# A change to a kernel

A Trainium2 kernel in Tile. Each change is traced through the code before it is run; then its result is given, and at the end why.

## The inputs

From the reference program:

~~~python
D_MODEL = 1024
BATCH = 1
SEQ = 1024
DEPTH = 1
DEC_BATCH = 8
DEC_SEQ = 8
PAST_LEN = 8192
PAGE_SIZE = 128
HEAD_DIM = 64
D_MIX = D_MODEL
D_A = D_MIX // 2
A_GROUPS = D_A // HEAD_DIM
CHUNK = 128
N_HEADS = (D_MIX - D_A) // HEAD_DIM
D_B = N_HEADS * HEAD_DIM
N_KV = 2
GQA = N_HEADS // N_KV
KV_COLS = N_KV * HEAD_DIM
CMP_BLOCK = 32
CMP_STRIDE = 16
CMP_RATIO = CMP_BLOCK // CMP_STRIDE
CMP_HIDDEN = 128
SLC_BLOCK = 64
TOP_N = 16
WINDOW = 512
ROPE_THETA = 10000.0
EPS = 1e-6
Q_BLOCK = 64
WIN_QBLOCK = 128
SCALE = HEAD_DIM ** -0.5
NEG = -1e30
FORCE = 1e9
D_IN = 3 * D_A + D_B + 6 * KV_COLS + 3 * N_HEADS + D_B
kernel_name = 'hymba_gmlp_nsa_decode_step'
_drawn_inputs = setup_inputs
def setup_inputs(seed: int = 0) -> dict:
    key = jax.random.key(seed)
    ks = jax.random.split(key, 17)
    n_pages = PAST_LEN // PAGE_SIZE
    n_used = DEC_BATCH * n_pages
    n_phys = n_used + max(1, n_used // 4)
    win_buf = min(WINDOW, PAST_LEN)
    def nrm(k, shape, scale):
        return jax.random.normal(k, shape, jnp.float32) * scale
    perm = jax.random.permutation(ks[4], n_phys)
    return {
        'x_prompt': nrm(ks[0], (BATCH, SEQ, D_MODEL), 1.0),
        'x_sample': nrm(ks[1], (DEC_BATCH, DEC_SEQ, D_MODEL), 1.0),
        'cache_kv': nrm(ks[2], (DEPTH, n_phys, PAGE_SIZE, 4, N_KV, HEAD_DIM), 1.0),
        'state_win': nrm(ks[3], (DEPTH, DEC_BATCH, win_buf, 2, N_KV, HEAD_DIM), 1.0),
        'page_table': perm[:n_used].reshape(DEC_BATCH, n_pages).astype(jnp.int32),
        'norm_g': 1.0 + nrm(ks[5], (DEPTH, D_MODEL), 0.02),
        'w_in': nrm(ks[6], (DEPTH, D_MODEL, D_IN), D_MODEL ** -0.5),
        'ln_g': 1.0 + nrm(ks[7], (DEPTH, D_A), 0.02),
        'ln_b': nrm(ks[8], (DEPTH, D_A), 0.02),
        'w_s': nrm(ks[9], (DEPTH, A_GROUPS, CHUNK, CHUNK), CHUNK ** -0.5),
        'b_s': 1.0 + nrm(ks[10], (DEPTH, A_GROUPS, CHUNK), 0.1),
        'cmp_pos': nrm(ks[11], (DEPTH, 2, CMP_BLOCK, HEAD_DIM), 0.1),
        'w_cmp1': nrm(ks[12], (DEPTH, 2, CMP_BLOCK * HEAD_DIM, CMP_HIDDEN), (CMP_BLOCK * HEAD_DIM) ** -0.5),
        'b_cmp1': nrm(ks[13], (DEPTH, 2, CMP_HIDDEN), 0.02),
        'w_cmp2': nrm(ks[14], (DEPTH, 2, CMP_HIDDEN, HEAD_DIM), CMP_HIDDEN ** -0.5),
        'w_out': nrm(ks[15], (DEPTH, D_MIX, D_MODEL), D_MIX ** -0.5),
        'final_g': 1.0 + nrm(ks[16], (D_MODEL,), 0.02),
    }
def setup_inputs(seed=0):
    import zlib
    import numpy as np
    out = dict(_drawn_inputs(seed))
    spreads = {}
    factors = {'cache_kv': 4.104,
     'ln_g': 2.831,
     'ln_b': 2.957,
     'cmp_pos': 5.563,
     'b_cmp1': 8.0,
     'final_g': 2.854}
    for name, (base, spread) in spreads.items():
        noise = np.random.default_rng([zlib.crc32(name.encode()), seed]).standard_normal(out[name].shape)
        drawn = base * np.exp(spread * noise) if base else spread * noise
        out[name] = __import__('jax').numpy.asarray(drawn.astype(out[name].dtype))
    for name, factor in factors.items():
        out[name] = (out[name] * factor).astype(out[name].dtype)
    return out
~~~

## The kernel

This version passes the check below. Parts that the changes do not touch are left out, as marked.

~~~python
from contextlib import ExitStack
import numpy as np
import concourse.bass as bass
import concourse.tile as tile
from concourse import mybir
from concourse.masks import make_identity
from concourse._compat import with_exitstack
F32 = mybir.dt.float32
F32R = mybir.dt.float32r
BF16 = mybir.dt.bfloat16
I32 = mybir.dt.int32
AF = mybir.ActivationFunctionType
ALU = mybir.AluOpType
AX = mybir.AxisListType
PSUM = bass.MemoryType.PSUM
DRAM = bass.MemoryType.DRAM
P = 128
SEQ = 1024
NS = 64
NB = 8
TD = 8
T = NS + SEQ
NT = 9
DM = 1024
KC = DM // P
DA = 512
HD = 64
PAST = 8192
EPS = 1e-6
NEG = -1e30
SCALE = 0.125
C_U, C_V, C_ZA, C_Q, C_KV, C_G, C_ZB = 0, 512, 1024, 1536, 2048, 2816, 2840
D_IN = 3352
TGRP = [(0, 364), (364, 362), (726, 362)]
def tok_cols(t):
    return (0, NS) if t == 0 else (NS + P * (t - 1), P)
@with_exitstack
# ... lines 38 to 44 left out
):
    nc = tc.nc
    V, A, G, TE, SY = nc.vector, nc.scalar, nc.gpsimd, nc.tensor, nc.sync
    def pool(es, name, bufs=1, space=None, side=None):
        kw = {} if space is None else {"space": space}
        if side is not None:
            kw["side"] = side
        if space is not DRAM:
            kw["reuse_waits"] = "tile"
        return es.enter_context(tc.tile_pool(name=name, bufs=bufs, **kw))
# ... lines 55 to 59 left out
    q_scr = dram.tile([2, SEQ, 512], F32, name="q_scr")
    b_scr = dram.tile([P, 4, T], F32, name="b_scr")
    kcv_scr = dram.tile([SEQ, 256], F32, name="kcv_scr")
    k_scr = dram.tile([SEQ, 256], F32, name="k_scr")
    a_scr = dram.tile([P, 4, T], F32, name="a_scr")
    g_scr = dram.tile([NS, 24], F32, name="g_scr")
    cp = pool(ctx, "cp")
    ident = cp.tile([P, P], F32, name="ident")
    make_identity(nc, ident)
    identb = cp.tile([P, P], BF16, name="identb")
    V.tensor_copy(identb, ident)
    pers = pool(ctx, "pers")
    vn = pers.tile([P, NT, 256], F32, name="vn")
    gates = pers.tile([P, NT, 24], F32, name="gates")
    V.memset(gates[:, 0, :], 0.0)
    qs_nat = pers.tile([P, 2, 512], F32, name="qs_nat")
    idx = pers.tile([P, 4, P], I32, name="idx")
    pgt = pers.tile([NB, 64], I32, name="pgt")
    SY.dma_start(pgt, page_table)
    idx3 = pers.tile([P, 64, 3], I32, name="idx3")
    gs = pers.tile([P, 4, 3], F32, name="gs")
    ks_nat = pers.tile([NS, 256], F32, name="ks_nat")
    with ExitStack() as es:
# ... lines 83 to 87 left out
        ptmp = pool(es, "ptmp", 2)
        psA = pool(es, "psA", 4, PSUM)
        psT = pool(es, "psT", 2, PSUM)
        xh = pxT.tile([P, KC, T], F32R, name="xh")
        xl = pxT.tile([P, KC, T], F32R, name="xl")
        def rstd_of(ms, scale=1.0):
            a, b, c = (ptmp.tile([P, NT], F32, name=f"rs{i}", tag=f"rs{i}", bufs=4)[:, :ms.shape[1]] for i in range(3))
            V.tensor_scalar(a, ms, scale, EPS, op0=ALU.mult, op1=ALU.add)
            V.reciprocal(b, a)
            A.activation(c, b, AF.Sqrt)
            V.tensor_tensor(b, c, c, op=ALU.mult)
            V.tensor_tensor(b, b, a, op=ALU.mult)
            V.tensor_scalar(b, b, -0.5, 1.5, op0=ALU.mult, op1=ALU.add)
            V.tensor_tensor(c, c, b, op=ALU.mult)
            return c
        def load_w(c0, n, perm=None, low=(V, V)):
            pw = pws[0]
            pws.reverse()
            wh = pw.tile([P, KC, 280], F32R, name="wh", tag="wh")
            wl = pw.tile([P, KC, 280], F32R, name="wl", tag="wl")
            for half in range(2):
                raw = praw.tile([P, 4, 280], F32, name="wraw", tag="wraw")
                src = w_in[0, half * 512:(half + 1) * 512, :]
                if perm is None:
                    SY.dma_start(raw[:, :, :n], src[:, c0:c0 + n].rearrange("(k p) n -> p k n", p=P))
                else:
                    for i, (cc, w) in enumerate(perm):
                        SY.dma_start(raw[:, :, i * w:(i + 1) * w],
                                     src[:, cc:cc + w].rearrange("(k p) n -> p k n", p=P))
                ks = slice(half * 4, half * 4 + 4)
                A.copy(wh[:, ks, :n], raw[:, :, :n])
                low[half].tensor_tensor(wl[:, ks, :n], raw[:, :, :n], wh[:, ks, :n].bitcast(F32), op=ALU.subtract)
            return wh, wl
        with ExitStack() as es2:
            px = pool(es2, "px", 2)
            gB = px.tile([P, DM], F32, name="gB", bufs=1)
            ss = px.tile([P, NT], F32, name="ss", bufs=1)
            V.memset(ss, 1.0)
            for group in ((1,), (2, 3), (4, 5, 6), (7, 8), (0,)):
                xts = []
                for t in group:
                    n = tok_cols(t)[1]
                    xt = px.tile([P, DM], F32, name="xt", tag="xt", bufs=4)
                    SY.dma_start(xt[:n], x_sample.rearrange("b t d -> (b t) d") if t == 0
                                 else x_prompt[0, (t - 1) * P:t * P, :])
                    if t == 1:
                        SY.dma_start(gB, norm_g[0:1, :].to_broadcast([P, DM]))
                        w_kv0 = load_w(C_KV, 256, low=(V, V))
                    sq = px.tile([P, DM], BF16, name="sq", tag="sq", bufs=1)
                    A.activation(sq[:n], xt[:n], AF.Square, accum_out=ss[:n, t:t + 1])
                    xts.append(xt)
                lo, hi = min(group), max(group) + 1
                r = rstd_of(ss[:, lo:hi], 1.0 / DM)
                for t, xt in zip(group, xts):
                    c0, n = tok_cols(t)
                    xn = px.tile([P, DM], F32, name="xn", tag="xn", bufs=3)
                    V.scalar_tensor_tensor(xn[:n], xt[:n], r[:n, t - lo:t - lo + 1], gB[:n], op0=ALU.mult, op1=ALU.mult)
                    for k4 in range(2):
                        pt = psT.tile([P, 4, P], F32, name="pt", tag="pt")
                        for k in range(4):
                            TE.transpose(pt[:, k, :n], xn[:n, (k4 * 4 + k) * P:(k4 * 4 + k + 1) * P], ident[:n, :n])
                        ksl = slice(k4 * 4, k4 * 4 + 4)
                        A.copy(xh[:, ksl, c0:c0 + n], pt[:, :, :n])
                        V.tensor_tensor(xl[:, ksl, c0:c0 + n], pt[:, :, :n], xh[:, ksl, c0:c0 + n].bitcast(F32),
                                        op=ALU.subtract)
            onb = px.tile([P, 9], F32, name="onb", bufs=1)
            SY.dma_start(onb, c_gather)
            ptb = px.tile([P, P, 4], I32, name="ptb", tag="sq", bufs=1)
            SY.dma_start(ptb.rearrange("p a b -> p (a b)"),
                         page_table.rearrange("(o b) n -> o (b n)", o=1).to_broadcast([P, NB * 64]))
            ptf = px.tile([P, P, 4], F32, name="ptf", bufs=1)
            V.tensor_copy(ptf, ptb)
            pg = px.tile([P, P], F32, name="pg", bufs=1)
            V.tensor_scalar(pg, ptf[:, :, 0], onb[:, 0:1], None, op0=ALU.mult)
            for i in range(1, 4):
                V.scalar_tensor_tensor(pg, ptf[:, :, i], onb[:, i:i + 1], pg, op0=ALU.mult, op1=ALU.add)
            for m, c in ((0, 3), (1, 6), (2, 7)):
                V.tensor_scalar(idx3[:, :, m].rearrange("p (a e) -> p a e", e=16),
                                ptf.rearrange("p (a b e) i -> p a b e i", b=2, e=16)[:, :, c // 4, :, c % 4],
                                256.0, onb[:, 8:9], op0=ALU.mult, op1=ALU.add)
            for j in range(4):
                V.tensor_scalar(idx[:, j, :], pg, 256.0, onb[:, 4 + j:5 + j], op0=ALU.mult, op1=ALU.add)
        late = pool(es, "late")
        v_sb = late.tile([P, NT, 512], F32, name="v_sb")
        aT = pk1.tile([P, 4, T], F32, name="aT")
        cosB = late.tile([P, NT, 64], F32, name="cosB")
        sinB = late.tile([P, NT, 64], F32, name="sinB")
# ... lines 175 to 178 left out
        lngB = late.tile([P, 512], F32, name="lngB")
        lnbB = late.tile([P, 512], F32, name="lnbB")
        SY.dma_start(lngB, ln_g[0:1, :].to_broadcast([P, 512]))
        SY.dma_start(lnbB, ln_b[0:1, :].to_broadcast([P, 512]))
        tril = late.tile([P, P], F32, name="tril")
        SY.dma_start(tril, c_tril)
        blk = late.tile([NS, NS], F32, name="blk")
        SY.dma_start(blk, c_blk)
        bsB = late.tile([P, 4, P], F32, name="bsB")
        for g in range(8):
            SY.dma_start(bsB[(g % 2) * 64:(g % 2) * 64 + 64, g // 2, :], b_s[0, g:g + 1, :].to_broadcast([64, P]))
        def proj_tok(w, n, evac):
            wh, wl = w
            for t in (1, 2, 3, 4, 5, 6, 7, 8, 0):
                c0, m = tok_cols(t)
                acc = psA.tile([P, 512], F32, name="acc", tag="acc")
                i = 0
                for k in range(KC):
                    for xx, ww in ((xh, wh), (xh, wl), (xl, wh)):
                        TE.matmul(acc[:, :n], xx[:, k, c0:c0 + P], ww[:, k, :n], start=(i == 0), stop=(i == 3 * KC - 1))
                        i += 1
                evac(t, m, acc)
        def proj_col(w, nblk, evac):
            wh, wl = w
            for cb in range(nblk):
                for t0, n in TGRP:
                    acc = psA.tile([P, 512], F32, name="acc", tag="acc")
                    i = 0
                    for k in range(KC):
                        for ww, xx in ((wh, xh), (wh, xl), (wl, xh)):
                            TE.matmul(acc[:, :n], ww[:, k, cb * P:(cb + 1) * P], xx[:, k, t0:t0 + n],
                                      start=(i == 0), stop=(i == 3 * KC - 1))
                            i += 1
                    evac(cb, t0, n, acc)
        def ev_v(half):
            def f(t, m, acc):
                A.activation(v_sb[:m, t, half * 256:half * 256 + 256], acc[:m, :256], AF.Gelu_apprx_tanh)
            return f
        wsT = late.tile([P, 8, P], F32, name="wsT")
        wsn = ptmp.tile([P, 8, P], F32, name="wsn", tag="wsn", bufs=1)
        SY.dma_start(wsn, w_s[0].rearrange("g t s -> t g s"))
        for g4 in range(2):
            pt = psT.tile([P, 4, P], F32, name="pt", tag="pt")
            for g in range(4):
                TE.transpose(pt[:, g, :], wsn[:, g4 * 4 + g, :], ident)
            V.tensor_tensor(wsT[:, g4 * 4:g4 * 4 + 4, :], pt, tril.unsqueeze(1).to_broadcast([P, 4, P]), op=ALU.mult)
        rep = late.tile([TD, NS], F32, name="rep")
        V.tensor_copy(rep.rearrange("s (b j) -> s b j", j=TD), ident[:TD, None, :TD].to_broadcast([TD, NB, TD]))
        pr = psT.tile([P, 512], F32, name="pr", tag="pt")
        w88 = late.tile([TD, 8, TD], F32, name="w88")
        V.tensor_copy(w88, wsT[:TD, :, :TD])
        TE.matmul(pr[:NS, :64], rep, w88.rearrange("s g t -> s (g t)"), start=True, stop=True)
        wbd = late.tile([NS, 8, NS], F32, name="wbd")
# ... lines 232 to 235 left out
        def ln_mix(t):
            c0, n = tok_cols(t)
            vt = v_sb[:n, t, :]
            V.tensor_scalar(vt, vt, mv[:n, t, 0:1], ln_r[t][:n], op0=ALU.subtract, op1=ALU.mult)
            G.tensor_tensor(vt, vt, lngB[:n], op=ALU.mult)
            G.tensor_tensor(vt, vt, lnbB[:n], op=ALU.add)
            if t == 0:
                SY.dma_start(new_v_s.rearrange("l b t c -> (l b t) c"), vt)
            pm = psT.tile([P, 4, P], F32, name="pm", tag="pt")
            for g in range(8):
                h0 = (g % 2) * 64
                TE.matmul(pm[h0:h0 + 64, g // 2, :n], v_sb[:n, t, g * 64:(g + 1) * 64],
                          wbd[:, g, :] if t == 0 else wsT[:, g, :], start=True, stop=True)
            if t == 0:
                for gp in range(4):
                    V.tensor_tensor(aT[:, gp, 0:NS].rearrange("p (b t) -> p b t", t=TD),
                                    pm[:, gp, :NS].rearrange("p (b t) -> p b t", t=TD),
                                    bsB[:, gp, None, :TD].to_broadcast([P, NB, TD]), op=ALU.add)
            else:
                V.tensor_tensor(aT[:, :, c0:c0 + n], pm, bsB, op=ALU.add)
        def rope(dst, src, t, n, nh):
            c = cosB[:n, t, None, :].to_broadcast([n, nh, 64])
            s1 = sinB[:n, t, None, 0:32].to_broadcast([n, nh, 32])
            s2 = sinB[:n, t, None, 32:64].to_broadcast([n, nh, 32])
            r1 = ptmp.tile([P, 4, 64], F32, name="r1", tag="r1")[:n, :nh]
            r2 = ptmp.tile([P, 4, 64], F32, name="r2", tag="r2")[:n, :nh]
            G.tensor_tensor(r1, src, c, op=ALU.mult)
            G.tensor_tensor(r2[:, :, 0:32], src[:, :, 32:64], s1, op=ALU.mult)
            G.tensor_tensor(r2[:, :, 32:64], src[:, :, 0:32], s2, op=ALU.mult)
            G.tensor_tensor(dst, r1, r2, op=ALU.add)
        def ev_kcv(t, m, acc):
            s = ptmp.tile([P, 256], F32, name="kcv", tag="kcv")
            A.copy(s[:m], acc[:m, :256])
            if t == 0:
                SY.dma_start(kvs[:, 0:256], s[:m])
            else:
                SY.dma_start(kvp[(t - 1) * P:t * P, 0:256], s)
                SY.dma_start(kcv_scr[(t - 1) * P:t * P, :], s)
        def ev_kv(br):
            def f(t, m, acc):
                s = ptmp.tile([P, 128], F32, name="kraw", tag="kraw")
                o = ptmp.tile([P, 256], F32, name="krot", tag="krot")
                A.copy(s[:m], acc[:m, 0:128])
                A.copy(vn[:m, t, br * 128:br * 128 + 128], acc[:m, 128:256])
                kd = ks_nat[:, br * 128:br * 128 + 128] if t == 0 else o[:m, 0:128]
                rope(kd.rearrange("p (h d) -> p h d", d=64), s[:m].rearrange("p (h d) -> p h d", d=64), t, m, 2)
                V_ = vn[:m, t, br * 128:br * 128 + 128]
                if t == 0:
                    if br == 0:
                        SY.dma_start(kvs[:, 256:384], kd)
                        SY.dma_start(kvs[:, 384:512], V_)
                    else:
                        for b in range(NB):
                            SY.dma_start(wins[b, 504:512, 0:128], ks_nat[b * TD:(b + 1) * TD, 128:256])
                            SY.dma_start(wins[b, 504:512, 128:256], vn[b * TD:(b + 1) * TD, 0, 128:256])
                else:
                    r0 = (t - 1) * P
                    SY.dma_start(k_scr[r0:r0 + P, br * 128:br * 128 + 128], kd)
                    if br == 0:
                        SY.dma_start(kvp[r0:r0 + P, 256:384], kd)
                        SY.dma_start(kvp[r0:r0 + P, 384:512], V_)
                    elif r0 >= 512:
                        SY.dma_start(winp[r0 - 512:r0 - 512 + P, 0:128], kd)
                        SY.dma_start(winp[r0 - 512:r0 - 512 + P, 128:256], V_)
                if br == 1:
                    A.copy(gates[:m, t, :], acc[:m, 256:280])
            return f
        w_v0 = load_w(C_V, 256)
        proj_tok(w_kv0, 256, ev_kcv)
        w_v1 = load_w(C_V + 256, 256)
        proj_tok(w_v0, 256, ev_v(0))
        w_kv1 = load_w(C_KV + 256, 256)
        proj_tok(w_v1, 256, ev_v(1))
        mv = late.tile([P, NT, 2], F32, name="mv")
        G.memset(mv, 1.0)
        ln_r = {}
        for g_ in ((1, 2, 3, 4, 5, 6, 7, 8), (0,)):
            for t in g_:
                n = tok_cols(t)[1]
                st = ptmp.tile([P, 6], F32, name="st", tag="st")
                V.bn_stats(st[:n], v_sb[:n, t, :])
                V.bn_aggr(mv[:n, t], st[:n])
            lo = min(g_)
            r = rstd_of(mv[:, lo:max(g_) + 1, 1])
            for t in g_:
                ln_r[t] = r[:, t - lo:t - lo + 1]
            for t in g_:
                ln_mix(t)
        w_kv2 = load_w(C_KV + 512, 280)
        proj_tok(w_kv1, 256, ev_kv(0))
        w_q0 = load_w(C_Q, 256)
        proj_tok(w_kv2, 280, ev_kv(1))
        def ev_q(h):
            def f(t, m, acc):
                src = acc[:m, :256].rearrange("p (g d) -> p g d", d=64)
                if t == 0:
                    raw = qs_nat[:NS, 0].rearrange("p (g h d) -> p g h d", h=2, d=64)[:, :, h, :]
                    A.mul(raw, src, SCALE)
                    rope(qs_nat[:NS, 1].rearrange("p (g h d) -> p g h d", h=2, d=64)[:, :, h, :], raw, t, m, 4)
                else:
                    s = ptmp.tile([P, 4, 64], F32, name="qraw", tag="qraw")
                    A.mul(s[:m], src, SCALE)
                    r = ptmp.tile([P, 4, 64], F32, name="qrot", tag="qrot")
                    rope(r, s, t, m, 4)
                    for i, x in ((0, s), (1, r)):
                        SY.dma_start(q_scr[i, (t - 1) * P:t * P, :]
                                     .rearrange("p (g h d) -> p g h d", h=2, d=64)[:, :, h, :], x)
            return f
        w_q1 = load_w(C_Q + 256, 256)
        proj_tok(w_q0, 256, ev_q(0))
        A.activation(gates, gates, AF.Sigmoid)
        SY.dma_start(g_scr, gates[:NS, 0, :])
        for p_ in range(4):
            for b2 in range(2):
                b = 2 * p_ + b2
                SY.dma_start(gs[b2 * 64:b2 * 64 + 64, p_, :],
                             g_scr[b * TD:(b + 1) * TD, :].rearrange("t (a k) -> a t k", k=3))
        w_u0 = load_w(C_U, 256)
        proj_tok(w_q1, 256, ev_q(1))
        def ev_u(i, fn):
            def f(cb, t0, n, acc):
                s = puz.tile([P, 364], F32, name="uz", tag="uz", bufs=3)
                A.activation(s[:, :n], acc[:, :n], fn)
                a = aT[:, 2 * i + cb, t0:t0 + n]
                G.tensor_tensor(a, a, s[:, :n], op=ALU.mult)
            return f
# ... lines 362 to 370 left out
        def ev_zb(i):
            def f(cb, t0, n, acc):
                s = puz.tile([P, 364], F32, name="uz", tag="uz", bufs=3)
                A.activation(s[:, :n], acc[:, :n], AF.Silu)
                SY.dma_start(b_scr[:, 2 * i + cb, t0:t0 + n], s[:, :n])
            return f
# ... lines 377 to 380 left out
    ocmp = pers2.tile([P, 4, 64], F32, name="ocmp")
    qb = pers2.tile([P, 2, NB, 64], F32, name="qb")
# ... lines 383 to 387 left out
    knT = pers2.tile([P, 2, NS], F32, name="knT")
    part_w = pers2.tile([P, 4, 2, 64], F32, name="part_w")
    st_w = pers2.tile([P, 4, 3, 2], F32, name="st_w")
    def keys_T(kv_t, kt):
        pk = psP.tile([P, 4, P], F32, name="pk3", tag="p")
        for i in range(4):
            TE.transpose(pk[:, i, :], kv_t[:, i, 0:P], ident)
        A.copy(kt, pk.rearrange("p a t -> p (a t)"))
        return kt
    def probs_T(Pt, n, pT):
        m = Pt.shape[1] // n
        pp_ = psP.tile([P, 4, P], F32, name="pp3", tag="p")
        for i in range(m):
            TE.transpose(pp_[:n, i, :], Pt[:, i * n:i * n + n], ident)
        V.tensor_copy(pT[:n, :m], pp_[:n, :m])
        return [pT[:n, i, :] for i in range(m)]
    def weighted(o, pTs, vals, first, last):
        for i, pT in enumerate(pTs):
            for r in range(4):
                TE.matmul(o[r * 32:r * 32 + 32, :], pT[:, r * 32:r * 32 + 32],
                          vals[r // 2][i][:, (r % 2) * 64:(r % 2) * 64 + 64],
                          start=(first and i == 0), stop=(last and i == len(pTs) - 1), tile_position=(0, r * 32))
    with ExitStack() as es:
# ... lines 411 to 418 left out
        c2r = pool(es, "c2r", side="right")
        causb = c2.tile([P, 2, P], BF16, name="causb")
        cmask = c2.tile([P, 8, 64], F32, name="cmask")
        def load_masks():
            causf = pt2.tile([P, 2, P], F32, name="causf", tag="G0", bufs=1)
            SY.dma_start(causf, c_caus.rearrange("i q k -> q i k"))
            V.tensor_copy(causb, causf)
            SY.dma_start(cmask, c_cmask.rearrange("(t q) m -> q t m", q=P))
        imp = c2.tile([P, 512], F32, name="imp")
        sumg = c2.tile([P, 32], F32, name="sumg")
        expm = c2.tile([P, P], F32, name="expm")
        z8 = c2.tile([P, 8], F32R, name="z8")
        zf = c2.tile([P, 8], F32, name="zf")
# ... lines 432 to 436 left out
        pet = c2a.tile([P, 32], F32, name="pet")
        SY.dma_start(pet, cmp_pos[0].rearrange("k s (b d) -> (k s b) d", d=32))
        b1 = c2a.tile([P, 2], F32, name="b1")
        SY.dma_start(b1, b_cmp1[0].rearrange("k x -> x k"))
        pp = psP.tile([P, 512], F32, name="pp", tag="p")
        TE.transpose(pp[:32, :P], pet, ident)
        pe = c2a.tile([P, 4, 8], F32, name="pe")
        for q in range(4):
            V.tensor_copy(pe[32 * q:32 * q + 32], pp[:32, :P].rearrange("p (kr q c) -> p kr q c", q=4, c=8)[:, :, q, :])
        w2 = c2a.tile([P, 2, 64], F32, name="w2")
        SY.dma_start(w2, w_cmp2[0].rearrange("k x d -> x k d"))
        pU = c2a.tile([P, 2, 4, 4, 67], F32, name="pU", tag="kT")
# ... lines 449 to 454 left out
        for j2 in range(2):
            R = c2r.tile([P, 2, 2, 256], F32, name="Rp", tag="w1raw")
# ... lines 457 to 465 left out
        w1h = c2w.tile([P, 4, 8, P], F32R, name="w1h")
        w1l = c2w.tile([P, 4, 8, P], F32R, name="w1l")
        pacc = psP.tile([P, 2, 2, 66], F32, name="pacc", tag="p")
        for kr in range(4):
            kv_, r_ = divmod(kr, 2)
            raw = c2r.tile([P, 8, P], F32, name="w1raw", tag="w1raw")
# ... lines 472 to 475 left out
            A.copy(w1h[:, kr], raw)
            V.tensor_tensor(w1l[:, kr], raw, w1h[:, kr].bitcast(F32), op=ALU.subtract)
            for c in range(8):
                TE.matmul(pacc[:, kv_], raw[:, c, :],
                          pU[:, kv_, c // 2].rearrange("p (h b) n -> p h b n", b=2)[:, :, c % 2, r_:r_ + 66],
                          start=(r_ == 0 and c == 0), stop=(r_ == 1 and c == 7))
        bias1 = c2a.tile([P, 2], F32, name="bias1")
        V.tensor_tensor(bias1, pacc[:, :, 0, 65], b1, op=ALU.add)
        Gp = c2r.tile([P, 2, 2, 64], F32, name="Gp", tag="w1raw")
        for k in range(2):
            A.activation(Gp[:, k], pacc[:, k, :, 0:64], AF.Gelu_apprx_tanh, bias=bias1[:, k:k + 1])
        kcP = c2a.tile([P, P], F32, name="kcP")
        vcP = c2a.tile([P, P], F32, name="vcP")
        V.memset(kcP, 0.0)
        V.memset(vcP, 0.0)
        pm = psP.tile([P, 512], F32, name="pm", tag="p")
# ... lines 492 to 497 left out
        kT = c2a.tile([P, 4, SEQ], F32R, name="kT", tag="kT")
        for kt in range(8):
            kd = c2r.tile([P, 4, 2, 64], F32, name="kd", tag="w1raw")
            for i in range(2):
                SY.dma_start(kd[:, :, i, :], k_scr[kt * P:(kt + 1) * P, :].rearrange("p (a d) -> p a d", d=64))
            pk = psP.tile([P, 4, P], F32, name="pk2", tag="p")
            for a in range(4):
                TE.transpose(pk[:, a, :], kd[:, a].rearrange("p i d -> p (i d)"), ident)
            o = kT[:, :, kt * P:(kt + 1) * P]
            A.copy(o, pk)
            V.tensor_tensor(o[64:], pk[64:], o[64:].bitcast(F32), op=ALU.subtract)
        early.close()
        newm = pat.tile([P, 4, NS], F32, name="newm", bufs=1)
        wmask = c2.tile([P, TD], F32, name="wmask")
        def sample_setup():
# ... lines 513 to 516 left out
            pk0 = psP.tile([P, 4, P], F32, name="pk0", tag="p")
            for br in range(2):
                TE.transpose(pk0[:, br, :NS], ks_nat[:, br * P:(br + 1) * P], ident[:NS, :NS])
            V.tensor_copy(knT, pk0[:, 0:2, :NS])
            V.memset(qb, 0.0)
            pqs = psP.tile([P, 2, 4, NS], F32, name="pqs", tag="p")
            for i in range(2):
                for g in range(4):
                    TE.transpose(pqs[:, i, g, :], qs_nat[:NS, i, g * P:(g + 1) * P], ident[:NS, :NS])
            for i in range(2):
                for h in range(2):
                    V.tensor_copy(qb[h * 64:h * 64 + 64, i, :, h * 32:h * 32 + 32].rearrange("p b (g t) -> p b g t", t=TD),
                                  pqs[h * 64:h * 64 + 64, i].rearrange("p g (b t) -> p b g t", t=TD))
        def compress_units(carry, load, c, acc):
            for j in range(4):
                Rs = load(j)
                for kv_ in range(2):
                    U = pu.tile([P, 2, 4, 258], F32R, name="U", tag="U")
                    for i, R in enumerate(Rs):
                        Tt = pr.tile([P, 4, 4, 32], F32, name="Tt", tag="Tt", bufs=3)
# ... lines 537 to 557 left out
        def window_a(p_):
            st = st_w[:, p_]
            kvt, kts = [], []
            for b2 in range(2):
                b = 2 * p_ + b2
                kv_t = pt2.tile([P, 4, 256], F32, name="kvw", tag=f"G{b2}", bufs=1)
# ... lines 564 to 568 left out
                kts.append(keys_T(kv_t, pat.tile([P, 512], F32, name="ktw", tag="PT", bufs=4)))
            ps = psS.tile([P, 512], F32, name="psw", tag="s")
            for b2 in range(2):
                TE.matmul(ps[b2 * 64:b2 * 64 + 64, :], qb[:, 1, 2 * p_ + b2, :], kts[b2], start=True, stop=True)
            pn = psS.tile([P, 512], F32, name="psn", tag="s")
# ... lines 574 to 577 left out
            Sw = pat.tile([P, 512], F32, name="Sw", tag="P", bufs=8)
            Sn = pat.tile([P, P], F32, name="Sn", tag="P", bufs=8)
# ... lines 580 to 587 left out
            s2 = pt2.tile([P, 1], F32, name="s2", tag="s2")
# ... lines 589 to 594 left out
        def window_b(p_, kvt, Sw, Sn):
            pw_ = probs_T(Sw, P, pat.tile([P, 4, P], F32, name="pTw", tag="PT", bufs=4))
            pn_ = probs_T(Sn, NS, pat.tile([P, 4, P], F32, name="pTn", tag="PT", bufs=4))
            o = psC.tile([P, 512], F32, name="ow", tag="x")
            weighted(o[:, 64:128], pw_, [[kvt[b2][:, i, P:2 * P] for i in range(4)] for b2 in range(2)], True, False)
            weighted(o[:, 64:128], pn_[1:2], [[vn[:NS, 0, P:2 * P]]] * 2, False, True)
            weighted(o[:, 0:64], pn_[0:1], [[vn[:NS, 0, 0:P]]] * 2, True, True)
            V.tensor_copy(part_w[:, p_], o[:, 0:128].rearrange("p (s d) -> p s d", d=64))
        def second_layer(p_, G2, kcT, vc):
            kc_ = pt2.tile([P, 512], F32, name="kcT", tag="kcT", bufs=2)
            pk = psC.tile([P, 512], F32, name="pk", tag="x")
# ... lines 606 to 608 left out
            vc_ = pt2.tile([P, 4, P], F32, name="vc", tag="vc", bufs=2)
            pv = psC.tile([P, 4, P], F32, name="pv", tag="x")
# ... lines 611 to 617 left out
        def cmp_scores(p_, kcT):
            ps = psC.tile([P, 512], F32, name="ps", tag="x")
            for b2 in range(2):
                TE.matmul(ps[b2 * 64:b2 * 64 + 64, :], qb[:, 0, 2 * p_ + b2, :], kcT[b2], start=True, stop=True)
            sm = pt2.tile([P, 4], F32, name="sm", tag="sm")
            V.tensor_reduce(sm[:, 1:2], ps[:, 1:512], axis=AX.X, op=ALU.max, negate=True)
            pc = pt2.tile([P, 512], F32, name="pc", tag="pc", bufs=1)
# ... lines 625 to 630 left out
        def cmp_importance(p_, pc):
            pi = psC.tile([P, 512], F32, name="pi", tag="x")
            TE.matmul(pi[32 * p_:32 * p_ + 32, :], sumg, pc, start=True, stop=True)
            V.tensor_copy(imp[32 * p_:32 * p_ + 32, :], pi[32 * p_:32 * p_ + 32, :])
            ptp = psP.tile([P, 4, P], F32, name="ptp", tag="p")
            for cc in range(4):
                TE.transpose(ptp[:, cc, :], pc[:, cc * P:(cc + 1) * P], ident)
            pcT = pt2.tile([P, 4, P], F32, name="pcT", tag="pcT", bufs=1)
            A.copy(pcT, ptp)
            return pcT
        def cmp_values(p_, pcT, vc):
            po = psC.tile([P, 512], F32, name="po", tag="x")
            for cc in range(4):
                for r in range(4):
                    TE.matmul(po[r * 32:r * 32 + 32, :64], pcT[:, cc, r * 32:r * 32 + 32],
                              vc[r // 2][:, cc, (r % 2) * 64:(r % 2) * 64 + 64],
                              start=(cc == 0), stop=(cc == 3), tile_position=(0, r * 32))
            V.tensor_scalar(ocmp[:, p_, :], po[:, :64], gs[:, p_, 0:1], None, op0=ALU.mult)
        def sample_compress():
# ... lines 650 to 666 left out
            for p_ in range(4):
                kcT, vc = [], []
                for b2 in range(2):
                    b = 2 * p_ + b2
                    carry = pt2.tile([P, 2, 4, 8], F32R, name="carry", tag="carry")
                    G2 = [None, None]
                    for c in range(2):
                        def load(j, b=b, c=c):
                            Rs = []
                            for i in range(2):
                                R = pr.tile([P, 4, 256], F32, name="R", tag="R")
                                for g in range(4):
                                    col = b * 16 + c * 8 + 4 * i + g
                                    G.indirect_dma_start(
                                        R[:, g, :], None, rows,
                                        bass.IndirectOffsetOnAxis(idx[:, j, col:col + 1], axis=0))
                                Rs.append(R)
                            return Rs
                        acc = [psC.tile([P, 2, 256], F32, name=f"acc{k}", tag="a", bufs=2) for k in range(2)]
# ... lines 686 to 692 left out
                        if c == 0:
# ... lines 694 to 697 left out
                            G2 = [pt2.tile([P, 2, 512], F32, name=f"G{k}", tag=f"G{k}", bufs=1) for k in range(2)]
                        for k in range(2):
                            V.tensor_copy(G2[k][:, :, c * 256:c * 256 + 256], acc[k])
                    bb = pt2.tile([P, 2], F32, name="bb", tag="bb")
# ... lines 702 to 710 left out
            sc = pt2.tile([P, 136], F32, name="sc", tag="sc", bufs=2)
# ... lines 712 to 717 left out
            m8 = pt2.tile([P, 16], F32, name="m8", bufs=1)
            selb = pt2.tile([P, 136], F32, name="selb", bufs=1)
            sd = pt2.tile([P, 136], F32, name="sd", tag="sc", bufs=2)
# ... lines 721 to 725 left out
            for p_, (ps, tag) in enumerate(((psC, "x"), (psS, "s"), (psS, "s"), (psP, "p"))):
                pb_ = ps.tile([P, 512], F32, name="pb3", tag=tag)
# ... lines 728 to 731 left out
        def prompt_attention():
            Qs = {}
            def prep(qt):
# ... lines 735 to 738 left out
                qn = pq.tile([P, 512], F32, name="qn", tag="qn", bufs=1)
                SY.dma_start(qn, q_scr[0, r0:r0 + P, :])
                qd = pq.tile([P, 8, 2, 64], F32, name="qd", tag="qd", bufs=1)
                for i in range(2):
                    SY.dma_start(qd[:, :, i, :], q_scr[1, r0:r0 + P, :].rearrange("p (a d) -> p a d", d=64))
                zbt = (pq if len(Qs) % 2 == 0 else pat).tile([P, 4, P], F32, name="zbt", tag="zbt", bufs=1)
                SY.dma_start(zbt, b_scr[:, :, NS + r0:NS + r0 + P])
                pc = psP.tile([P, 4, P], F32, name="pqc", tag="p")
                for g in range(4):
                    TE.transpose(pc[:, g, :], qn[:, g * P:(g + 1) * P], ident)
                qcT = pq.tile([P, 4, P], F32, name="qcT", tag="qcT", bufs=1)
                A.copy(qcT, pc)
                qh = pq.tile([P, 8, P], F32R, name="qh", tag="qh", bufs=1)
                ql = pq.tile([P, 8, P], F32R, name="ql", tag="ql", bufs=1)
                for hf in range(2):
                    pq_ = psP.tile([P, 4, P], F32, name="pqr", tag="p")
# ... lines 755 to 761 left out
            def cmp_a(Q):
                qt = Q["qt"]
                ps = psS.tile([P, 512], F32, name="psc", tag="s")
                for g in range(4):
                    TE.matmul(ps[:, g * P:(g + 1) * P], Q["qcT"][:, g, :], kcP, start=True, stop=True)
                pcs = pat.tile([P, 8, 64], F32, name="pcs", tag="P", bufs=8)
                V.tensor_tensor(pcs, ps.rearrange("p (a m) -> p a m", m=64),
                                cmask[:, qt, None, :].to_broadcast([P, 8, 64]), op=ALU.add)
                st = pat.tile([P, 3, 8], F32, name="stc", tag="stc")
# ... lines 771 to 782 left out
            def cmp_b(Q, pcs):
                pp_ = psP.tile([P, 4, P], F32, name="ppc", tag="p")
                for g in range(4):
                    TE.transpose(pp_[:, g, :], pcs.rearrange("p a m -> p (a m)")[:, g * P:(g + 1) * P], ident)
                pcT = pat.tile([P, 4, P], F32, name="pcTp", tag="PT", bufs=4)
                A.copy(pcT, pp_)
                return pcT
            def cmp_c(Q, pcT):
                Q["o"] = psO.tile([P, 4, P], F32, name="o", tag="o")
                TE.matmul(Q["o"].rearrange("p g q -> p (g q)"), vcP, pcT.rearrange("p g q -> p (g q)"),
                          start=True, stop=False)
            def att_a(Q, g, br):
# ... lines 795 to 799 left out
                st = pat.tile([P, 3, 2, 2], F32, name="st", tag="st", bufs=6)
                Ps = []
                for h in range(2):
                    gh = g * 2 + h
                    Sx = []
                    for ci, (x0, n) in enumerate(chunks):
                        ps = psS.tile([P, 512], F32, name="ps", tag="s")
# ... lines 807 to 821 left out
                    for ci, (x0, n) in enumerate(chunks):
                        pe_ = pat.tile([P, 512], F32, name="Pe", tag="P", bufs=8)
# ... lines 824 to 828 left out
            def att_b(Q, g, br, k0, chunks, st, Ps):
# ... lines 830 to 836 left out
                for ci, (x0, n) in enumerate(chunks):
                    for h in range(2):
# ... lines 839 to 843 left out
                        pp_ = psP.tile([P, 4, P], F32, name="ppp", tag="p")
                        for a in range(n // P):
                            TE.transpose(pp_[:, a, :], pe_[:, a * P:(a + 1) * P], ident)
                        pT = pat.tile([P, 4, P], F32, name="pT", tag="PT", bufs=4)
# ... lines 848 to 891 left out
        def work(step):
            qt, g, br = step
            return 1 + (1 if g is None else qt + 1 if br == 0 else min(qt + 1, 5))
# ... lines 895 to 912 left out
    with ExitStack() as es:
# ... lines 914 to 923 left out
        fgB = p3b.tile([P, DM], F32, name="fgB", bufs=1)
        woh = pwo2.tile([P, KC, DM], F32R, name="woh")
        raws, wol = [], []
        zbs = c3.tile([P, 4, NS], F32, name="zbs")
        mts = c3.tile([P, KC, NS], F32, name="mts")
        zero = c3.tile([P, 64], F32, name="zero")
        G.memset(zero, 0.0)
        both = c3.tile([P, P], F32, name="both")
# ... lines 932 to 934 left out
        def at(step, fn):
            todo.setdefault(step, []).append(fn)
        def big(name):
            pbig.reverse()
            return pbig[0].tile([P, DM], F32, name=name, tag="big")
        def wo_load(k):
            raw = pwo.tile([P, DM], F32, name="wor", tag="wo", bufs=KC)
            raws.append(raw)
            if k < 4:
                SY.dma_start(raw, w_out[0, k * P:(k + 1) * P, :])
            else:
                for h in range(2):
                    r0 = DA + h * 256 + (k - 4) * 64
                    SY.dma_start(raw[h * 64:h * 64 + 64], w_out[0, r0:r0 + 64, :])
        def wo_split(k):
            raw = raws[k]
            if k:
                wol.append(pwo.tile([P, DM], F32R, name="wol", tag="wo", bufs=KC))
            else:
                wol.append(pwo1.tile([P, DM], F32R, name="wol0"))
            (A.copy if k % 2 else V.tensor_copy)(woh[:, k], raw)
            (V if k % 2 else V).tensor_tensor(wol[k], raw, woh[:, k].bitcast(F32), op=ALU.subtract)
        def rsqrt(y, x, t):
            V.tensor_scalar(t.bitcast(I32), x.bitcast(I32), 1, None, op0=ALU.logical_shift_right)
            V.tensor_scalar(y.bitcast(I32), t.bitcast(I32), -1.0, float(0x5f3759df), op0=ALU.mult, op1=ALU.add)
            for three in (3.0, 12.0, 768.0):
                V.tensor_scalar(t, x, y, y, op0=ALU.mult, op1=ALU.mult)
                V.tensor_scalar(y, t, three, y, op0=ALU.subtract, op1=ALU.mult)
        class OutTile:
            def __init__(self, t):
                self.t = t
            def load(self):
                c0 = NS + (self.t - 1) * P
                self.mt = p3b.tile([P, KC, P], F32, name="mt", tag="mt", bufs=1)
                SY.dma_start(self.mt[:, 0:4], a_scr[:, :, c0:c0 + P])
                SY.dma_start(self.mt[:, 4:8], b_scr[:, :, c0:c0 + P])
            def high(self):
                self.mh = p3b.tile([P, 64 + KC * P], F32R, name="mh", tag="mh")[:, :KC * P].rearrange(
                    "p (k t) -> p k t", t=P)
                A.copy(self.mh, self.mt)
            def low(self):
                self.ml = p3b.tile([P, 64 + KC * P], F32R, name="ml", tag="ml")[:, :KC * P].rearrange(
                    "p (k t) -> p k t", t=P)
                V.tensor_tensor(self.ml, self.mt, self.mh.bitcast(F32), op=ALU.subtract)
            def residual(self):
                self.xt = big("xo")
                SY.dma_start(self.xt, x_prompt[0, (self.t - 1) * P:self.t * P, :])
            def product(self, i):
                hf, i = divmod(i, 3 * KC)
                if i == 0:
                    self.acc = psC.tile([P, 512], F32, name="yacc", tag="a", bufs=2)
                k, c = divmod(i, 3)
                mm, ww = ((self.mh, woh[:, k]), (self.mh, wol[k]), (self.ml, woh[:, k]))[c]
                TE.matmul(self.acc, mm[:, k], ww[:, hf * 512:hf * 512 + 512], start=(i == 0),
                          stop=(i == 3 * KC - 1))
            def add(self, hf, acc):
                x = self.xt[:, hf * 512:hf * 512 + 512]
                V.tensor_tensor(x, x, acc, op=ALU.add)
            def square(self):
                junk = p3b.tile([P, DM], BF16, name="junk", tag="junk", bufs=1)
                self.ss = p3b.tile([P, 4], F32, name="ss3", tag="ss3")
                A.activation(junk, self.xt, AF.Square, accum_out=self.ss[:, 0:1])
            def root(self, total=None):
                ss = self.ss
                V.tensor_scalar(ss[:, 1:2], ss[:, 0:1] if total is None else total, 1.0 / DM, EPS, op0=ALU.mult,
                                op1=ALU.add)
                rsqrt(ss[:, 3:4], ss[:, 1:2], ss[:, 2:3])
            def norm(self):
                xt = self.xt
                V.tensor_scalar(self.ss[:, 3:4], self.ss[:, 3:4], -1.0 / 8192, None, op0=ALU.mult)
                V.scalar_tensor_tensor(xt, xt, self.ss[:, 3:4], fgB, op0=ALU.mult, op1=ALU.mult)
                SY.dma_start(y_prompt[0, (self.t - 1) * P:self.t * P, :], xt)
        class SampleTile(OutTile):
            def __init__(self):
                self.mt = mts
            def zero(self):
                self.wh = p3b.tile([P, 64 + KC * P], F32R, name="mhs", tag="mh")
                self.wl = p3b.tile([P, 64 + KC * P], F32R, name="mls", tag="ml")
                self.mh, self.ml = (w[:, 64:].rearrange("p (k t) -> p k t", t=P)[:, :, 0:64] for w in (self.wh, self.wl))
                for w in (self.wh, self.wl):
                    G.tensor_copy(w[:, 0:64], zero)
                    G.tensor_copy(w[:, 64:].rearrange("p (k t) -> p k t", t=P)[:, :, 64:P],
                                  zero[:, None, :].to_broadcast([P, KC, 64]))
            def residual(self):
                xf = pkv[1].tile([P, 2, 512], F32, name="xf", tag="kv")
                self.xt, self.fg = xf[:, 0], xf[:, 1]
                for hf in range(2):
                    hs, cs = slice(hf * 64, hf * 64 + 64), slice(hf * 512, hf * 512 + 512)
                    SY.dma_start(self.xt[hs], x_sample.rearrange("b t d -> (b t) d")[:, cs])
                    SY.dma_start(self.fg[hs], final_g.rearrange("(o d) -> o d", o=1)[:, cs].to_broadcast([NS, 512]))
            def split(self, ks):
                A.copy(self.mh[:, ks], mts[:, ks])
                V.tensor_tensor(self.ml[:, ks], mts[:, ks], self.mh[:, ks].bitcast(F32), op=ALU.subtract)
            def product(self, i):
                if i == 0:
                    self.acc = psC.tile([P, 512], F32, name="yaccs", tag="a", bufs=2)
                j, k = divmod(i, 3 * KC // 2)
                c, k = divmod(k, KC // 2)
                k += j * KC // 2
                mm, ww = ((self.wh, woh[:, k]), (self.wh, wol[k]), (self.wl, woh[:, k]))[c]
                for hf in range(2):
                    c0 = k * P + 64 - hf * 64
                    TE.matmul(self.acc, mm[:, c0:c0 + P], ww[:, hf * 512:hf * 512 + 512],
                              start=(i == 0 and hf == 0), stop=(i == 3 * KC - 1 and hf == 1))
            def finish(self):
                xt = self.xt
                V.tensor_tensor(xt, xt, self.acc, op=ALU.add)
                junk = p3b.tile([P, DM], BF16, name="junk", tag="junk", bufs=1)
                self.ss = p3b.tile([P, 4], F32, name="ss3", tag="ss3")
                A.activation(junk[:, :512], xt, AF.Square, accum_out=self.ss[:, 0:1])
                V.tensor_tensor(xt, xt, self.fg, op=ALU.mult)
                tot = psP.tile([P, 512], F32, name="tot", tag="p")
# ... lines 1047 to 1054 left out
        def load(p_, e):
            tiles = []
            for b2 in range(2):
                b = 2 * p_ + b2
                kv_t = pkv[len(taken) % 12 >= 4].tile([P, 4, 256], F32, name="kv", tag="kv")
# ... lines 1060 to 1075 left out
        def start_pair(C):
            C["part"] = p3.tile([P, 16, 64], F32, name="part", tag="part", bufs=1)
            C["st"] = p3.tile([P, 4, 18], F32, name="st3", tag="st3")
        def step_a(C, e, kts):
            p_ = C["p"]
            Sx = p3.tile([P, 512], F32, name="Sx", tag="S")
            ps = psS.tile([P, 512], F32, name="pss", tag="s")
# ... lines 1083 to 1091 left out
        def exps(C, e, Sx):
            st = C["st"]
            A.activation(Sx, Sx, AF.Exp, bias=st[:, 2, e:e + 1], accum_out=st[:, 1, e:e + 1])
        def step_b(Sx):
            return probs_T(Sx, P, p3.tile([P, 4, P], F32, name="pT3", tag="pT3", bufs=3))
        def step_c(C, e, pTs, kvt):
            vals = [[kvt[b2][:, i, P:2 * P] for i in range(4)] for b2 in range(2)]
            if e % 8 == 0:
                C["o"] = psO.tile([P, 512], F32, name="o3", tag="o")
            weighted(C["o"][:, (e % 8) * 64:(e % 8) * 64 + 64], pTs, vals, True, True)
            if e % 8 == 7:
                V.tensor_copy(C["part"][:, e - 7:e + 1], C["o"].rearrange("p (s d) -> p s d", d=64))
        def join_a(C):
            st, sw = C["st"], st_w[:, C["p"]]
            V.tensor_copy(st[:, 0, 16:17], sw[:, 0, 0:1])
            V.tensor_reduce(st[:, 3, 0:1], st[:, 0, 0:17], axis=AX.X, op=ALU.max, negate=True)
            A.activation(st[:, 2, 0:17], st[:, 0, 0:17], AF.Exp, bias=st[:, 3, 0:1])
        def join_b(C):
# ... lines 1110 to 1118 left out
            oj = p3.tile([P, 64], F32, name="oj", tag="oj")
# ... lines 1120 to 1124 left out
        def join_c(C):
            p_ = C["p"]
            pt_ = psP.tile([P, 4, P], F32, name="ptf3", tag="p")
# ... lines 1128 to 1142 left out
        late = 3 * KC + 3 * KC // 2
# ... lines 1144 to 1161 left out
        def products(step, share):
            due = [q for q in range(pos[0], len(prods)) if when[q] <= step]
            m = int(round(len(due) * share))
            for q in due[:m]:
                o, i = prods[q]
                o.product(i)
                if i == 3 * KC - 1 and o is not sample:
                    o.acc0 = o.acc
            pos[0] += m
        def step_k(i):
            return [keys_T(kvs_[i][b2], p3.tile([P, 512], F32, name="kt3", tag="kt3", bufs=4)) for b2 in range(2)]
# ... lines 1173 to 1236 left out
_INS = ['x_prompt', 'x_sample', 'cache_kv', 'state_win', 'page_table', 'norm_g', 'w_in', 'ln_g', 'ln_b',
        'w_s', 'b_s', 'cmp_pos', 'w_cmp1', 'b_cmp1', 'w_cmp2', 'w_out', 'final_g']
_OUTS = [((1, 1024, 1024), 'float32'), ((8, 8, 1024), 'float32'), ((1, 1, 1024, 4, 2, 64), 'float32'),
         ((1, 1, 512, 2, 2, 64), 'float32'), ((1, 8, 8, 4, 2, 64), 'float32'), ((1, 8, 512, 2, 2, 64), 'float32'),
         ((1, 8, 8, 512), 'float32')]
def _constants():
# ... lines 1243 to 1245 left out
    pos = np.concatenate([np.tile(PAST + np.arange(TD), NB), np.arange(SEQ)]).astype(f)
# ... lines 1247 to 1269 left out
def kernel(**inputs):
# ... lines 1271 to 1276 left out
    for name, a in given.items():
        arrays[f"in_{name}_dram"] = a
        args.append(nc.dram_tensor(f"in_{name}_dram", a.shape, mybir.dt.from_np(a.dtype), kind="ExternalInput").ap())
    for i, (shape, dtype) in enumerate(_OUTS):
        dt = mybir.dt.from_np(np.dtype(dtype))
        args.append(nc.dram_tensor(f"out_{i}_dram", shape, dt, kind="ExternalOutput").ap())
# ... lines 1283 to 1287 left out
~~~

## The check

Each version is built for the chip and then run in the instruction-level simulator with its race detector on. The run must end, and the outputs must be finite and agree with the reference within bounds. A version can fail by a data race, a semaphore race, a deadlock, NaN or inf, wrong values, a read of memory that it has not written, or a refusal by the build. The simulator fills memory that was never written with NaN and refuses most reads of bytes that still belong to an earlier tile. Tile gives a tile its slot at its first write; tiles of one tag take their slots in the order in which the code first writes them, while other ready work may be reordered; a deadlock over slots is found when the kernel is built.

## Change 1, to the kernel above

~~~diff
--- before.py
+++ after.py
@@ -121,6 +121,8 @@
         with ExitStack() as es2:
             px = pool(es2, "px", 2)
             gB = px.tile([P, DM], F32, name="gB", bufs=1)
+            table = ptmp.tile([P, 1], F32, name="table", bufs=1)
+            A.activation(table, ident[:, 0:1], AF.Sqrt)
             ss = px.tile([P, NT], F32, name="ss", bufs=1)
             V.memset(ss, 1.0)
             for group in ((1,), (2, 3), (4, 5, 6), (7, 8), (0,)):
@@ -132,7 +134,7 @@
                                  else x_prompt[0, (t - 1) * P:t * P, :])
                     if t == 1:
                         SY.dma_start(gB, norm_g[0:1, :].to_broadcast([P, DM]))
-                        w_kv0 = load_w(C_KV, 256, low=(V, V))
+                        w_kv0 = load_w(C_KV, 256, low=(G, V))
                     sq = px.tile([P, DM], BF16, name="sq", tag="sq", bufs=1)
                     A.activation(sq[:n], xt[:n], AF.Square, accum_out=ss[:n, t:t + 1])
                     xts.append(xt)
@@ -235,8 +237,13 @@
                             blk.rearrange("p (b t) -> p b t", t=TD), op=ALU.mult)
         def ln_mix(t):
             c0, n = tok_cols(t)
+            st = ptmp.tile([P, 6], F32, name="st", tag="st")
+            mv = ptmp.tile([P, 2], F32, name="mv", tag="mv")
             vt = v_sb[:n, t, :]
-            V.tensor_scalar(vt, vt, mv[:n, t, 0:1], ln_r[t][:n], op0=ALU.subtract, op1=ALU.mult)
+            V.bn_stats(st[:n], vt)
+            V.bn_aggr(mv[:n], st[:n])
+            r = rstd_of(mv[:, 1:2])[:n]
+            V.tensor_scalar(vt, vt, mv[:n, 0:1], r, op0=ALU.subtract, op1=ALU.mult)
             G.tensor_tensor(vt, vt, lngB[:n], op=ALU.mult)
             G.tensor_tensor(vt, vt, lnbB[:n], op=ALU.add)
             if t == 0:
@@ -306,23 +313,10 @@
         proj_tok(w_v0, 256, ev_v(0))
         w_kv1 = load_w(C_KV + 256, 256)
         proj_tok(w_v1, 256, ev_v(1))
-        mv = late.tile([P, NT, 2], F32, name="mv")
-        G.memset(mv, 1.0)
-        ln_r = {}
-        for g_ in ((1, 2, 3, 4, 5, 6, 7, 8), (0,)):
-            for t in g_:
-                n = tok_cols(t)[1]
-                st = ptmp.tile([P, 6], F32, name="st", tag="st")
-                V.bn_stats(st[:n], v_sb[:n, t, :])
-                V.bn_aggr(mv[:n, t], st[:n])
-            lo = min(g_)
-            r = rstd_of(mv[:, lo:max(g_) + 1, 1])
-            for t in g_:
-                ln_r[t] = r[:, t - lo:t - lo + 1]
-            for t in g_:
-                ln_mix(t)
         w_kv2 = load_w(C_KV + 512, 280)
         proj_tok(w_kv1, 256, ev_kv(0))
+        for t in range(NT):
+            ln_mix(t)
         w_q0 = load_w(C_Q, 256)
         proj_tok(w_kv2, 280, ev_kv(1))
         def ev_q(h):
~~~

### Trace

1. The diff, in order.
 - (a) A new `table = ptmp.tile([P, 1], F32, name="table", bufs=1)`, written by `A.activation(table, ident[:, 0:1], AF.Sqrt)`; it touches ScalarE, ident and a new ptmp tag.
 - (b) `load_w(C_KV, 256, low=(G, V))`: half 0's subtraction into wl goes to GpSimd.
 - (c) `ln_mix` gets its own `st` [P, 6] and `mv` [P, 2] tiles (ptmp, 2 slots each), calls `rstd_of(mv[:, 1:2])[:n]`, and scales with those.
 - (d) The late tile `mv` [P, NT, 2], `G.memset(mv, 1.0)`, the dict `ln_r` and the group loop go.
 - (e) `for t in range(NT): ln_mix(t)` now stands after `proj_tok(w_kv1, 256, ev_kv(0))`, with t = 0 first instead of last.

2. Place (a). Does the activation read something written? `make_identity(nc, ident)` writes all of ident before it, and `V.tensor_copy(identb, ident)` has already read it. The input is column 0 with values 0 and 1, so the roots are 0 and 1, both finite. The output is [128, 1] F32 in SBUF, legal for ScalarE. No one reads `table` afterwards, so it carries no value anywhere. With one slot and one write it waits for no slot. This place closes on the `make_identity` line.

3. Place (b). Is `low[0].tensor_tensor(wl[:, 0:4, :256], raw[:, :, :256], wh[:, 0:4, :256].bitcast(F32), op=ALU.subtract)` legal on GpSimd? raw comes from praw, wh and wl from pws, and `load_w` gives none of them a PSUM tile, so GpSimd's ban on PSUM is not met. Both inputs are F32, the output F32R, 4 bytes each. The semantics are the same subtraction. raw is written by the DMA, wh by `A.copy(wh[:, ks, :n], raw[:, :, :n])`. Tile tracks both producers and inserts the waits, across engines as well. Half 1 writes wl[:, 4:8] on VectorE, disjoint from half 0. Does the reader see both? The matmuls of `proj_tok(w_kv0, ...)` read ww[:, k, :256] for k 0..7, a tracked dependency on both writers. Values unchanged.

4. Places (d) and (e), on order. Is v_sb complete when ln_mix reads it? `proj_tok(w_v0, 256, ev_v(0))` and `proj_tok(w_v1, 256, ev_v(1))` both precede the new loop and write columns 0:256 and 256:512 of v_sb[:m, t]. For t = 0, m = 64 and vt = v_sb[:64, 0, :], fully written. For t = 4 and t = 8, m = 128, all rows written. `ev_kv(0)` writes vn, ks_nat, kraw and krot, none of which ln_mix touches.
 aT: ln_mix(0) writes columns 0:64, ln_mix(1) 64:192, ln_mix(8) 960:1088; `ev_u` reads aT much later. Complete for all of T = 1088.

5. Slots in the moved block. Could they lock? `w_kv2 = load_w(...)` still stands before `proj_tok(w_kv1, ...)`, and `w_q0 = load_w(...)` after it as before. pws alternates in the same order, so weight slots see the same sequence. In each ln_mix the tag "pt" of psT (2 slots) takes one `pm`, whose last reader is the following aT write on VectorE; it is freed before the one two trips later needs it. Tags rs0, rs1 and rs2 have 4 slots each, and one trip takes one of each: a, b and c of trip t are finished before trip t+4 asks for them, since c's last reader is the `V.tensor_scalar(vt, ...)` of trip t. st and mv have 2 slots, both last read within their trip. No cycle.

6. Place (c), shapes and semantics. `V.bn_stats(st[:n], vt)` writes [n, 6], `V.bn_aggr(mv[:n], st[:n])` writes [n, 2], mean in column 0 and variance in column 1, the same columns the removed `mv[:n, t, 0:1]` and `mv[:, lo:..., 1]` used. `rstd_of` slices its tiles by `ms.shape[1]` = 1, giving [P, 1], and `[:n]` cuts rows. As scalar operands both mv[:n, 0:1] and r are F32 [n, 1], one dtype for both, as the Trainium skill's VectorE page asks of two scalars in one instruction. For t = 1 to 8, n = 128, so mv is fully written before it is read.

7. Place (c) at t = 0, the first trip. Who writes rows 64..127 of mv? `c0, n = tok_cols(t)` gives (0, 64). The only writer of the new tile is `V.bn_aggr(mv[:n], st[:n])`, so rows 0..63. The next line is `r = rstd_of(mv[:, 1:2])[:n]`: the argument is `mv[:, 1:2]`, all 128 rows, and the `[:n]` cut comes only on the result. Inside, `V.tensor_scalar(a, ms, scale, EPS, op0=ALU.mult, op1=ALU.add)` has a of shape [128, 1] and ms of [128, 1], so it reads mv[64:128, 1].

8. Does anything fill those rows? The removed code had `G.memset(mv, 1.0)` over the whole [P, NT, 2] tile, which gave rows 64..127 of index 0 the value 1.0 for its `rstd_of` call over group (0,). That memset is gone and no other takes its place. The analogous call in the first phase, `rstd_of(ss[:, lo:hi], 1.0 / DM)`, stays covered by `V.memset(ss, 1.0)`.
 Could an earlier tile of tag "mv" have filled the slot? The loop is `range(NT)`, so t = 0 makes the first tile of this tag, and its slot is first written here, with 64 rows. Even bytes left by another tile would not be this tile's data. Both possibilities are a read of bytes this tile never wrote.

9. Is the damage visible in outputs? The result rows 64..127 of a, b and c are dropped by `[:n]`, so y, new_v_s and the mixing see only valid rows. The value comparison alone would not notice. The check, however, counts a read of memory that has not been written as a failure, and such memory holds NaN, so the first `V.tensor_scalar` in `rstd_of` takes it in directly. The dependence is on the code's shapes, not on scheduling: every schedule issues this read.

10. Remaining place: `st`. `V.bn_aggr(mv[:n], st[:n])` reads only the rows `bn_stats` wrote; closed. The GpSimd pair `G.tensor_tensor(vt, vt, lngB[:n])` and the `lnbB` one work on the same rows, unchanged in form and with Tile's waits between them.

11. Weighing. Places (a), (b), (d), (e) and the slot order close. One fault remains, certain on every schedule: at t = 0 `rstd_of(mv[:, 1:2])` reads partitions 64..127 of a tile with only 64 rows written. The neighbouring classification would be NaN on the way, since those bytes are NaN if untouched; the cause and first event is the unwritten read itself. The forecast is a failure by reading unwritten memory.

Verdict before the run: it reads memory that it has not written, or goes out of bounds (chance of passing: 4 in 100).

### Result

The version read memory that it had not written, or went out of bounds.

~~~text
RuntimeError: Attempt to read data for sbuf tensor mv_1551 (id: 146) accessed memory that's partially uninitialized
~~~

## Trying a fix

Steps 7 and 8 found this fault: the message's tensor `mv_1551` is the tile `mv` of `ln_mix(0)`, and "partially uninitialized" fits its rows 64 to 127. A repair has to fill those rows before `rstd_of`; a memset beside the tile restores what `G.memset(mv, 1.0)` supplied.

~~~diff
--- before.py
+++ after.py
@@ -240,4 +240,5 @@
             st = ptmp.tile([P, 6], F32, name="st", tag="st")
             mv = ptmp.tile([P, 2], F32, name="mv", tag="mv")
+            V.memset(mv, 1.0)
             vt = v_sb[:n, t, :]
             V.bn_stats(st[:n], vt)
~~~

All 128 rows of each `mv` are now written before `rstd_of` reads them, and `V.bn_aggr(mv[:n], st[:n])` then replaces the valid rows, ordered by Tile as an overlapping write. Rows 64 to 127 at t = 0 hold a finite 1.0 and are dropped by `[:n]`. No tile or slot is added. The remaining risk is a second fault behind the first; steps 4 and 5 find none. Chance of passing: 91 in 100.

The patched version passed the check.

The run confirms that filling the rows ends the refusal and that the rest of change 1 passes with it; the patched version was not run on a chip. The patch cures the unwritten read and keeps the whole change. It adds nine memsets, one per `ln_mix` call, although only the call at t = 0 leaves rows unwritten. By the code a memset at t = 0 alone, or a row count passed to `rstd_of`, would also do; neither was run. The second fills no rows, so the sentence before the patch that a repair has to fill them goes too far: it is enough that no unwritten row is read.

## Why change 1 failed

The rule is the stated check: a read of unwritten memory can fail a version, even where the result is dropped. The passing kernel also passed all rows at t = 0, but `G.memset(mv, 1.0)` had filled them.

By the code a chip would not give wrong output from the unwritten rows: each operation in `rstd_of` works partition by partition, and `[:n]` drops rows 64 to 127. A chip was not run.

The trace in hindsight. The forecast was right. Step 7 decided it, by following `mv[:, 1:2]` against the single writer `mv[:n]`; step 8 closed the way out by finding the lost memset and no earlier write of the tile. Both hold. Recounted: n = 64 at t = 0, 64 rows unwritten, `aT` complete at 960 + 128 = 1088.

The first result settles step 11's doubt between NaN and an unwritten read: the read itself was refused. It left open the values after the `table` activation, the GpSimd subtraction and the moved block. The patched version keeps all three and passed, which bears out steps 2 to 5, on slots in the build and on values in the simulator. Step 3 takes `praw` and `pws` to be SBUF although their pool lines are left out; the pass agrees with that.

To carry over. When a shared, pre-filled statistics tile is replaced by a fresh tile per call, compare the partitions written with those a helper reads for the shortest tile, and look for the memset that went with the removed block. A slice on the helper's result does not narrow its input.
